# A change to a kernel

A Trainium2 kernel in raw Bass. Each change is traced through the code before it is run; then its result is given, and at the end why.

## The inputs

From the reference program:

~~~python
D_MODEL = 1024
BATCH = 1
SEQ = 256
DEPTH = 2
DEC_BATCH = 1
DEC_SEQ = 512
PAST_LEN = 128
F32 = jnp.float32
NORM_EPS = 1e-6
HEAD_DIM = 64
ROT_DIM = HEAD_DIM // 4
ROPE_THETA = 500000.0
A_PATTERNS = ((128, 1), (512, 4), (2048, 16))
A_GROUPS = len(A_PATTERNS)
A_HEADS = 6
A_WIDTH = A_HEADS * HEAD_DIM
A_QKV = A_GROUPS * A_WIDTH
B_HEADS = 4
B_HEAD_DIM = 128
B_WIDTH = B_HEADS * B_HEAD_DIM
B_CONV = 3
B_CHUNK = 64
C_HEADS = 4
C_QK_DIM = HEAD_DIM
C_V_DIM = 2 * C_QK_DIM
C_QK_WIDTH = C_HEADS * 2 * C_QK_DIM
C_WIDTH = C_HEADS * C_V_DIM
C_QBLK = 128
N_BRANCH = 3
BRANCH_WIDTH = A_WIDTH + B_WIDTH + C_WIDTH
D_FF = -(-8 * D_MODEL // (3 * 256)) * 256
IN_SPLITS = (A_QKV, A_QKV, A_QKV, B_WIDTH, B_WIDTH, B_WIDTH, 4 * B_HEADS,
             C_QK_WIDTH, C_QK_WIDTH, C_WIDTH, N_BRANCH * D_MODEL)
IN_COLS = sum(IN_SPLITS)
IN_OFFSETS = tuple(int(v) for v in np.cumsum(IN_SPLITS)[:-1])
kernel_name = "hybrid_dilated_mlstm_diffattn_encoder"
def setup_inputs(seed: int = 0) -> dict:
    key = jax.random.key(seed)
    ks = jax.random.split(key, 24)
    def nrm(k, shape, scale):
        return jax.random.normal(k, shape, F32) * scale
    def gain(k, shape):
        return 1.0 + 0.05 * jax.random.normal(k, shape, F32)
    forget_mask = jnp.array([0.0, 1.0, 0.0, 1.0], F32)[None, :, None]
    forget_init = jnp.linspace(3.0, 6.0, B_HEADS, dtype=F32)[None, None, :]
    return {
        "x_prompt": nrm(ks[0], (BATCH, SEQ, D_MODEL), 1.0),
        "x_sample": nrm(ks[1], (DEC_BATCH, DEC_SEQ, D_MODEL), 1.0),
        "norm1_g": gain(ks[2], (DEPTH, D_MODEL)),
        "w_in": nrm(ks[3], (DEPTH, D_MODEL, IN_COLS), D_MODEL ** -0.5),
        "a_qn_g": gain(ks[4], (DEPTH, HEAD_DIM)),
        "a_kn_g": gain(ks[5], (DEPTH, HEAD_DIM)),
        "b_conv_w": nrm(ks[6], (DEPTH, B_CONV, B_WIDTH), B_CONV ** -0.5),
        "b_conv_b": nrm(ks[7], (DEPTH, B_WIDTH), 0.02),
        "b_wq": nrm(ks[8], (DEPTH, B_HEADS, B_HEAD_DIM, B_HEAD_DIM), B_HEAD_DIM ** -0.5),
        "b_wk": nrm(ks[9], (DEPTH, B_HEADS, B_HEAD_DIM, B_HEAD_DIM), B_HEAD_DIM ** -0.5),
        "b_gate_bias": nrm(ks[10], (DEPTH, 4, B_HEADS), 0.1) + forget_mask * forget_init,
        "b_hn_g": gain(ks[11], (DEPTH, B_WIDTH)),
        "c_qn_g": gain(ks[12], (DEPTH, C_QK_DIM)),
        "c_kn_g": gain(ks[13], (DEPTH, C_QK_DIM)),
        "c_lambda": nrm(ks[14], (DEPTH, 4, C_QK_DIM), 0.1),
        "c_hn_g": gain(ks[15], (DEPTH, C_V_DIM)),
        "w_branch": nrm(ks[16], (DEPTH, BRANCH_WIDTH, D_MODEL), B_WIDTH ** -0.5),
        "w_out": nrm(ks[17], (DEPTH, D_MODEL, D_MODEL), D_MODEL ** -0.5),
        "norm2_g": gain(ks[18], (DEPTH, D_MODEL)),
        "w_ffn_in": nrm(ks[19], (DEPTH, D_MODEL, 2 * D_FF), D_MODEL ** -0.5),
        "w_ffn_out": nrm(ks[20], (DEPTH, D_FF, D_MODEL), D_FF ** -0.5),
    }
def setup_inputs(seed=0):
    import zlib
    import numpy as np
    out = dict(_drawn_inputs(seed))
    spreads = {}
    factors = {'a_qn_g': 8.0, 'a_kn_g': 8.0}
    for name, (base, spread) in spreads.items():
        noise = np.random.default_rng([zlib.crc32(name.encode()), seed]).standard_normal(out[name].shape)
        drawn = base * np.exp(spread * noise) if base else spread * noise
        out[name] = jnp.asarray(drawn.astype(out[name].dtype))
    for name, factor in factors.items():
        out[name] = (out[name] * factor).astype(out[name].dtype)
    return out
~~~

## The kernel

This version passes the check below. Parts that the changes do not touch are left out, as marked.

~~~python
from contextlib import ExitStack
import concourse.bass as bass
from concourse import mybir
import numpy as np
F32 = mybir.dt.float32
F32R = mybir.dt.float32r
ALU = mybir.AluOpType
ACT = mybir.ActivationFunctionType
AX_X = mybir.AxisListType.X
P = 128
D = 1024
KD = D // P
DEPTH = 2
SEQS = ((0, 2), (2, 4))
NT = 6
TOK = NT * P
HALF_TOK = TOK // 2
BANKS = 3
HALVES = tuple(slice(q * HALF_TOK, (q + 1) * HALF_TOK) for q in range(2))
EPS = 1e-6
HD = 64
# ... lines 22 to 24 left out
A_W = A_H * HD
A_DIL = (1, 4, 16)
B_H = 4
B_W = B_H * P
C_H = 4
C_W = C_H * P
# ... lines 31 to 36 left out
COL_C = COL_BG + 16
COL_GATE = COL_C + 3 * C_W
MIX_ROWS = ((0, 3), (3, 4), (7, 4))
# ... lines 40 to 46 stand in the diff
    chunks = []
    for g in range(A_G):
        for part in range(3):
            col = part * A_G * A_W + g * A_W
            chunks.append(("a", [("in", 2 * j, 2, col, A_W) for j in range(4)]))
    chunks.append(("bc", [("in", 0, 8, COL_B + h * P, P) for h in range(B_H)]))
# ... lines 53 to 73 stand in the diff
def chunk_of(s):
    kind = s[0]
    if kind == "piece":
        return s[1], None
    if kind == "bc":
# ... lines 79 to 93 stand in the diff
        for s, (t0, n) in enumerate(SEQS):
# ... lines 95 to 108 left out
        early = folded > units[u][3][-1]
# ... lines 110 to 120 left out
PREPS, UNITS, A_ORDER = prep_list()
LAST_USE = [1 + max(u for u, x in enumerate(UNITS) if p in x[3]) for p in range(len(PREPS))]
def token_rows(g, s, t, halo):
    t0, n = SEQS[s]
# ... lines 125 to 155 left out
B_UNITS = [(s, h) for s in range(2) for h in range(B_H)]
# ... lines 157 to 172 left out
C_HEADS = [(s, h) for s in (1, 0) for h in range(C_H)]
C_UNITS = [(H, t) for H, (s, h) in enumerate(C_HEADS) for t in range(SEQS[s][1])]
# ... lines 175 to 177 left out
C_FOLDS = [f for H in range(len(C_HEADS)) for f in c_folds(H)]
# ... lines 179 to 181 left out
        slot = []
# ... lines 183 to 216 left out
def side_needs(s):
    kind = s[0]
    if kind == "a_load":
        return ("piece", 3 * PREPS[s[1]][0] + 3, 1) if PREPS[s[1]][0] < 2 else ("bc", 1, 1)
    if kind == "b_rows":
# ... lines 222 to 229 stand in the diff
def tile_of(m):
    return m if m < NT else FFN_TILES[m - NT]
def schedule():
    steps = [("rms", 0), ("first", 0), ("first", 1), ("rms", 1), ("first", 2), ("first", 3), ("norm", 0), ("rms", 2),
             ("first", 4), ("first", 5), ("norm", 1), ("rms", 3), ("first", 6), ("first", 7)]
    for t in range(4):
        steps += [("piece", 0, t), ("norm", t + 2)] + ([("rms", t + 4)] if t < 2 else []) + [("piece", 1, t)]
    steps += [("piece", 0, 4), ("piece", 0, 5), ("piece", 1, 4), ("piece", 1, 5)]
# ... lines 238 to 258 stand in the diff
            continue
        ready = bool(side) and (side_needs(side[0][0]) is None or side_needs(side[0][0]) in gone)
        d = dense[0] if dense else None
        blocked = d is None or (d[0] == "branch" and (
            ("turn", d[1], NT - 1) if d[1] < 2 else ("c_flip", 3 if d[3] else 7)) not in gone) or (
# ... lines 264 to 276 left out
    done = 0
    for i, (t, h) in enumerate(WOUT):
        steps.append(("wout", t, h))
        if (t, h) == (2, 0):
            steps.append(("ffn_split",))
        if done < NT and i >= WOUT.index((FFN_TILES[done], 1)):
            steps.append(("rms", NT + done))
            if done:
                steps.append(("norm", NT + done - 1))
            done += 1
    steps += [("rms", NT + t) for t in range(done, NT)] + [("norm", 2 * NT - 1)]
    return steps
STEPS = schedule()
DENSE = dense_of(STEPS)
INDEX = {s: n for n, s in enumerate(DENSE)}
# ... lines 292 to 298 stand in the diff
HEADS = {s: i for i, s in enumerate([s for s in STAGED if s[0] == "piece" and (
    s[1] % 3 < 2 if s[1] < 9 else s[1] in (C_C, C_C + 1))])}
PLAIN = {s: i for i, s in enumerate([s for s in STAGED if s not in HEADS])}
# ... lines 302 to 304 left out
        before = [s for s in DENSE[DONE_AT[c - 2]:] if chunk_of(s)[0] == c - 1]
        before = [s for s in before if INDEX[s] < min(n for x, n in INDEX.items() if chunk_of(x)[0] == c)]
# ... lines 307 to 313 left out
        self.eng, self.sem, self.n, self.base = eng, sem, 0, 0
# ... lines 315 to 322 left out
def build(nc, io):
    ctx = ExitStack()
    with ctx:
        def sb(name, shape, dt=F32):
            return ctx.enter_context(nc.sbuf_tensor(name, shape, dt))
        def sem(name):
            s = ctx.enter_context(nc.semaphore(name))
            sems.append(s)
            return s
        sems = []
        def dram(name, shape):
            return nc.dram_tensor(name, shape, F32, kind="Internal").ap()
# ... lines 335 to 337 left out
        b_vo = dram("b_vo", (TOK, 2, B_H, P))
        qkv_c = dram("qkv_c", (TOK, 3, C_W))
# ... lines 340 to 346 stand in the diff
        wh, wl = sb("wh", [P, 2, 4, SUB], F32R), sb("wl", [P, 2, 4, SUB], F32R)
        oh, ol = sb("oh", [P, 4, TOK], F32R), sb("ol", [P, 4, TOK], F32R)
        wraw = sb("wraw", [P, RAW, SUB])
        ident = sb("ident", [P, P])
        masks = sb("masks", [P, 8, P])
        rope = sb("rope", [P, 4, 16])
        wide = sb("wide", [P, D])
        stage = sb("stage", [P, SLOTS, 512])
# ... lines 355 to 366 left out
        unit_s = sb("unit_s", [P, 64])
        c_s = sb("c_s", [P, 4, 8])
        c_z = sb("c_z", [P, 3, 4])
        arena_floats = 10496
        arena = sb("arena", [P, arena_floats])
        ps = ctx.enter_context(nc.psum_tensor("ps", [P, 8, 512], F32))
        used = {}
        def area(phase, n):
            at = used.get(phase, 0)
            used[phase] = at + n
            assert at + n <= arena_floats, (phase, at + n)
            return arena[:, at:at + n]
# ... lines 379 to 388 left out
        m_in = area("am", 2 * A_G * OUT_PART).rearrange("p (r g n) -> p r g n", r=2, g=A_G)
# ... lines 390 to 426 stand in the diff
        a_gain_in = sem("a_gain_in")
        gain1_in = sem("gain1_in")
        gain2_in = sem("gain2_in")
        w_in_s = [sem(f"w_loaded{r}") for r in range(RAW)]
        w_hi = sem("w_hi")
        w_lo = sem("w_lo")
        d_done = sem("d_done")
# ... lines 434 to 445 stand in the diff
        a_loaded = [sem(f"a_loaded{i}") for i in range(3)]
        a_edge = sem("a_edge")
        h_sq, h_ss, h_rstd, h_scaled, h_ready = (sem("h_" + x) for x in ("sq", "ss", "rstd", "scaled", "ready"))
# ... lines 449 to 458 left out
        b_conv, b_exp, b_u_s, b_qk, b_qke, b_dg, b_dec, b_sc, b_wt, b_nd, b_h, b_sq, b_ssq, b_rs, b_fin = (
            sem("b_" + x) for x in ("conv", "exp", "u", "qk", "qke", "dg", "dec", "sc", "wt", "nd", "h", "sq",
                                    "ssq", "rs", "fin"))
# ... lines 462 to 467 left out
        c_tr, c_qkt, c_sc, c_mx, c_ex, c_a, c_ptr, c_pt, c_pv, c_ov = (
            sem("c_" + x) for x in ("tr", "qkt", "sc", "mx", "ex", "a", "ptr", "pt",
                                    "pv", "ov"))
        co_sq, co_ss, co_rs, co_n = (sem("co_" + x) for x in ("sq", "ss", "rs", "n"))
        c_fl, c_fhi, c_flo = sem("c_fl"), sem("c_fhi"), sem("c_flo")
        r_hi, r_lo = sem("r_hi"), sem("r_lo")
        x_new = sem("x_new")
# ... lines 475 to 477 left out
        for u, (g, s, t, _) in enumerate(UNITS):
# ... lines 479 to 514 left out
# ... lines 515 to 526 stand in the diff
# ... lines 527 to 542 left out
        with nc.Fori(0, DEPTH) as layer:
            with nc.Block() as block:
# ... lines 545 to 575 left out
                def _(sp):
# ... lines 577 to 619 left out
                    sp.wait_ge(x_saved, 16)
                @block.gpsimd
                def _(pool):
                    def wait_stage(m):
                        for i in range(SLOTS):
# ... lines 625 to 632 stand in the diff
                        else:
                            pool.wait_ge(act_staged, PLAIN[step] + 1)
                        if step[0] == "bg":
# ... lines 636 to 642 stand in the diff
                        else:
# ... lines 644 to 647 left out
                            elif c < C_C:
                                dst = b_vo[rows, c - C_BVO].rearrange("p h e -> p (h e)")
                                src = slot[:, 0:B_W]
# ... lines 651 to 708 stand in the diff
                        r = p % 3
                        if p == 0:
                            pool.wait_ge(n_xn, NT)
                            pool.wait_ge(x_saved, 16)
# ... lines 713 to 802 left out
                    for step in STEPS:
# ... lines 804 to 862 left out
# ... lines 863 to 876 stand in the diff
                def _(act):
# ... lines 878 to 893 left out
                    def rms(m):
                        t = tile_of(m)
                        if m >= NT:
                            act.wait_ge(x_new, WOUT.index((t, 1)) + 1)
                        if m >= 2:
                            act.wait_ge(n_xn, m - 1)
                        s = norm_s[:, m % 2, :]
                        chain.link(act.activation(x_sq, x[:, t, :], ACT.Square, accum_out=s[:, 0:1]))
                        rstd(s[:, 1:2], s[:, 0:1], D).then_inc(n_rstd, 1)
# ... lines 903 to 913 left out
                    def dense(step):
# ... lines 915 to 932 left out
                        elif kind == "bg":
                            dst = stage_slot(step)[0:16, 0:HALF_TOK]
                            act.wait_ge(d_done, n + 1)
                            act.activation(dst, ps_bank(n)[0:16, 0:HALF_TOK], ACT.Copy).then_inc(act_staged, 1)
                        elif kind == "gate":
                            dst = stage_slot(step)[:, 0:HALF_TOK]
                            act.wait_ge(d_done, n + 1)
                            sigmoid(dst, ps_bank(n)[:, 0:HALF_TOK]).then_inc(act_staged, 1)
# ... lines 941 to 953 stand in the diff
# ... lines 954 to 1061 left out
                        elif kind == "c_turn":
# ... lines 1063 to 1065 left out
                            if u == 0:
                                act.wait_ge(b_store, 16 * len(B_UNITS))
                            if u >= 2:
                                act.wait_ge(c_pv, u - 1)
                            act.activation(c_at[:, u % 2, 0:n * P], side[:, AT_TURN:AT_TURN + n * P], ACT.Copy).then_inc(c_pt, 1)
                        elif kind == "c_norm":
# ... lines 1072 to 1078 stand in the diff
                        elif kind == "c_flip":
                            H = step[1]
# ... lines 1081 to 1087 stand in the diff
                            for j in range(4):
                                f_split(0, FFN_SUB0 + j, 0, j)
                    def f_split(i, base, half, j):
                        act.wait_ge(w_in_s[base % RAW], 64 * i + 16 * (base // RAW + 1))
                        act.activation(wh[:, half, j, :], wraw[:, base % RAW, :], ACT.Copy).then_inc(w_hi, 1)
# ... lines 1093 to 1133 left out
                def _(dve):
# ... lines 1135 to 1184 left out
                                          ).then_inc(h_ready, 1)
# ... lines 1186 to 1192 stand in the diff
                        kind = step[0]
                        if step in HEADS:
# ... lines 1195 to 1208 stand in the diff
                                if j:
# ... lines 1210 to 1212 left out
                        elif kind == "turn":
# ... lines 1214 to 1228 stand in the diff
                    def side_step(step):
# ... lines 1230 to 1433 left out
                                                     ).then_inc(c_a, 1)
# ... lines 1435 to 1450 stand in the diff
                            dve.tensor_tensor(o, o, c_hgain[:, :].unsqueeze(1).to_broadcast([P, n, P]), ALU.mult
                                              ).then_inc(co_n, 1)
                        elif kind == "c_flip":
                            H = step[1]
# ... lines 1455 to 1461 stand in the diff
                                f_split(0, FFN_SUB0 + j, 0, j)
                    def f_split(i, base, half, j):
                        dve.wait_ge(w_hi, 12 * i + (base + 1))
                        dve.tensor_tensor(wl[:, half, j, :], wraw[:, base % RAW, :], wh[:, half, j, :].bitcast(F32),
                                          ALU.subtract).then_inc(w_lo, 1)
# ... lines 1467 to 1515 left out
                def _(pe):
# ... lines 1517 to 1527 left out
                    def dense(step):
# ... lines 1529 to 1532 left out
                        if kind == "piece" or kind == "wout":
                            if kind == "piece":
                                c, t = step[1:]
                            else:
                                t, c = step[1], C_OUT + step[2]
                                pe.wait_ge(r_lo, KD if t >= NT // 2 else 2 * KD)
                            w = CHUNKS[c][1][0][4]
                            if c == 0:
                                pe.wait_ge(n_lo, t + 1)
                            for k in range(KD):
# ... lines 1543 to 1547 left out
                                mm = product(bank[:, 0:w], th, tl, bh, bl, k == 0, k == KD - 1)
                            mm.then_inc(d_done, 1)
                        elif kind in ("bc", "bg", "gate", "branch"):
# ... lines 1551 to 1557 stand in the diff
                                else:
                                    pe.wait_ge(c_flo, 4 if step[3] else len(C_HEADS))
# ... lines 1560 to 1597 left out
                    def side_step(step):
# ... lines 1599 to 1687 left out
                        elif kind == "b_out":
# ... lines 1689 to 1702 left out
                            mm.then_inc(b_nd, 1)
                        elif kind == "c_fold":
# ... lines 1705 to 1711 stand in the diff
                                    mm = pe.transpose(side[:, at:at + P], c_in[:, w, t, :], ident[:, :])
                                    at += P
                            mm.then_inc(c_tr, 1)
# ... lines 1715 to 1738 left out
                        elif kind == "c_out":
                            u = step[1]
                            H, t = C_UNITS[u]
                            n = SEQS[C_HEADS[H][0]][1]
# ... lines 1743 to 1749 stand in the diff
                            mm.then_inc(c_pv, 1)
                        elif kind == "c_flip":
# ... lines 1752 to 1761 stand in the diff
# ... lines 1762 to 1821 left out
    arrays, io = {}, {}
# ... lines 1823 to 1826 left out
        io[name] = nc.dram_tensor(f"in_{name}", a.shape, _mybir.dt.from_np(a.dtype), kind="ExternalInput").ap()
    for name, shape in _OUTS:
        io[name] = nc.dram_tensor(f"out_{name}", shape, F32, kind="ExternalOutput").ap()
# ... lines 1830 to 1832 left out
~~~

## The check

Each version is built for the chip and then run in the instruction-level simulator with its race detector on. The run must end, and the outputs must be finite and agree with the reference within bounds. A version can fail by a data race, a semaphore race, a deadlock, NaN or inf, wrong values, a read of memory that it has not written, or a refusal by the build. The simulator fills memory that was never written with NaN and refuses most reads of bytes that still belong to an earlier tile.

## Change 1, to the kernel above

~~~diff
--- before.py
+++ after.py
@@ -40,7 +40,7 @@
 RAW = 3
 SLOTS = 3
 GSLOTS = 5
-PSLOTS = 3
+PSLOTS = 5
 SUB = 1024
 OUT_PART = A_W + 2 * A_H
 def chunk_list():
@@ -53,21 +53,21 @@
     chunks.append(("bg", [("in", 0, 8, COL_BG, 16)]))
     for i in (1, 2):
         chunks.append(("bvo", [("in", 2 * j, 2, COL_B + i * B_W, B_W) for j in range(4)]))
-    gates = [("gate", [("in", 0, 8, COL_GATE + (4 * i + j) * P, P) for j in range(4)]) for i in range(6)]
-    chunks += gates[0:2]
+    gate = lambda b, d: ("in", 0, 8, COL_GATE + (KD * b + d) * P, P)
+    for i in range(2):
+        chunks.append(("gate", [gate(2, 4 * i + j) for j in range(4)]))
     for i in range(3):
         chunks.append(("c", [("in", 2 * j, 2, COL_C + i * C_W, C_W) for j in range(4)]))
-    chunks += gates[2:6]
-    for b, parts in ((0, ((0, 1), (2, 3))), (1, (range(4),)), (2, (range(4),))):
-        for part in parts:
-            chunks.append(("branch", [("branch", *MIX_ROWS[b], 2 * j * P, 2 * P) for j in part]))
+    for b in range(2):
+        for i in range(4):
+            chunks.append(("mix", [gate(b, 2 * i), gate(b, 2 * i + 1), ("branch", *MIX_ROWS[b], 2 * i * P, 2 * P)]))
+    chunks.append(("branch", [("branch", *MIX_ROWS[2], 2 * j * P, 2 * P) for j in range(4)]))
     for h in range(2):
         chunks.append(("out", [("wout", 2 * j, 2, h * 512, 512) for j in range(4)]))
     return chunks
 CHUNKS = chunk_list()
 FIRST_SUB = [sum(len(s) for _, s in CHUNKS[:c]) for c in range(len(CHUNKS) + 1)]
-C_BC, C_BG, C_BVO, C_C, C_BRANCH, C_OUT = 9, 10, 11, 15, 22, 26
-C_GATE = (13, 14, 18, 19, 20, 21)
+C_BC, C_BG, C_BVO, C_GATE, C_C, C_MIX, C_BRANCH, C_OUT = 9, 10, 11, 13, 15, 18, 26, 27
 FFN_SUB0 = FIRST_SUB[-1]
 WOUT = [(3, 0), (4, 0), (3, 1), (4, 1), (5, 0), (5, 1), (0, 0), (0, 1), (1, 0), (2, 0), (1, 1), (2, 1)]
 FFN_TILES = (3, 4, 5, 0, 1, 2)
@@ -79,15 +79,15 @@
         return C_BC, s[1]
     if kind == "bg":
         return C_BG, 0
-    if kind == "gate":
-        return C_GATE[(8 * s[1] + s[2]) // 4], s[2] % 4
-    if kind == "branch":
-        b, j = s[1], s[2] // 2
-        return (C_BRANCH + j // 2, j % 2) if b == 0 else (C_BRANCH + 1 + b, j)
+    if kind in ("gate", "branch"):
+        b, d = s[1:3]
+        if b < 2:
+            return C_MIX + 4 * b + d // 2, d % 2 if kind == "gate" else 2
+        return (C_GATE + d // 4, d % 4) if kind == "gate" else (C_BRANCH, d // 2)
     if kind == "wout":
         return C_OUT + s[2], None
     return None, None
-GAP_A, GAP_B, GAP_C, ROUND = (1, 2, 4, 2.5), (4, 4, 6), 4, 0.45
+GAP_A, GAP_B, GAP_C, ROUND = (1, 2, 4, 2.5), (4, 4, 6), 3.7, 0.45
 def prep_list():
     order, preps, units = [], [], []
     for g in range(A_G):
@@ -222,8 +222,6 @@
         return ("bg", 1)
     if kind == "c_fold":
         return ("piece", C_C + 2, NT - 1)
-    if kind == "c_norm" and s[1] >= 4:
-        return ("c_flip", s[1] - 4)
     return None
 def dense_of(steps):
     return [s for s in steps if s[0] in ("piece", "bc", "bg", "gate", "branch", "turn", "wout")]
@@ -238,21 +236,25 @@
     dense = [("piece", 2, t) for t in range(NT)] + [("piece", c, t) for c in range(3, 9) for t in range(NT)]
     dense += [("bc", h, q) for h in range(B_H) for q in range(2)] + [("bg", q) for q in range(2)]
     dense += [("piece", c, t) for c in range(C_BVO, C_BVO + 2) for t in range(NT)]
-    dense += [("gate", 0, d, q) for d in range(KD) for q in range(2)]
+    dense += [("gate", 2, d, q) for d in range(KD) for q in range(2)]
     dense += [("piece", c, t) for c in range(C_C, C_C + 3) for t in range(NT)]
-    dense += [("gate", b, d, q) for b in (1, 2) for d in range(KD) for q in range(2)]
-    for d in range(KD):
-        dense += [("branch", 0, d, q) for q in range(2)]
-        if d < NT:
-            dense.append(("turn", 1, d))
-        if d + 2 < NT:
-            dense.append(("turn_load", 1, d + 2))
-    dense += [("branch", 1, d, q) for d in range(KD) for q in range(2)]
+    jobs = [(d, q) for d in range(KD) for q in range(2)]
+    for b in range(2):
+        for i in range(len(jobs) + 2):
+            if i < len(jobs):
+                dense.append(("gate", b, *jobs[i]))
+                if b == 1 and i < 2:
+                    for t in range(3 * i, 3 * i + 3):
+                        dense.append(("turn", 1, t))
+                        if t + 2 < NT:
+                            dense.append(("turn_load", 1, t + 2))
+            if i >= 2:
+                dense.append(("branch", b, *jobs[i - 2]))
     dense += [("branch", 2, d, q) for q in (1, 0) for d in range(KD)]
     side, gone, since = side_order(), set(), 0
     flips, normed = list(range(len(C_HEADS))), {}
     while dense or side or flips:
-        if flips and flips[0] in normed and ("gate", 2, KD - 1, 1) in gone and (
+        if flips and flips[0] in normed and ("gate", 1, KD - 1, 1) in gone and ("c_norm", 7) in gone and (
                 len(dense_of(steps)) > normed[flips[0]] or not dense or not side and dense[0] == ("branch", 2, 0, 0)):
             steps.append(("c_flip", flips.pop(0)))
             gone.add(steps[-1])
@@ -292,7 +294,6 @@
 DONE_AT = [1 + max(n for s, n in INDEX.items() if chunk_of(s)[0] == c) for c in range(len(CHUNKS))]
 STAGED = [s for s in DENSE if s[0] in ("piece", "bc", "bg", "gate")]
 STAGE = {s: m for m, s in enumerate(STAGED)}
-FLIP_BANK = [s for s in STEPS if s[0] in ("c_fold", "c_flip")]
 MIXES = {s: i for i, s in enumerate([s for s in DENSE if s[0] == "branch"])}
 MIX_LAST = len(MIXES) - 2 * KD
 MIX_LIST = list(MIXES)
@@ -340,7 +341,7 @@
         o_tok = dram("o_tok", (TOK, B_W))
         gates_b = dram("gates_b", (16, TOK))
         nmx_d = dram("nmx_d", (2, B_H, TOK))
-        gate_t = dram("gate_t", (3, D, TOK))
+        gate_t = dram("gate_t", (D, TOK))
         mix_t = dram("mix_t", (D, TOK))
         x_save = dram("x_save", (TOK, D))
         xh, xl = sb("xh", [P, KD, TOK], F32R), sb("xl", [P, KD, TOK], F32R)
@@ -390,37 +391,41 @@
         m_w = area("am", 64)
         m_sc = area("am", A_G * A_W).rearrange("p (g h c) -> p g h c", g=A_G, h=A_H)
         m_o = area("am", 2 * A_W).rearrange("p (r n) -> p r n", r=2)
-        b_w = area("b", 2 * B_W).rearrange("p (i h e) -> p i h e", i=2, h=B_H)
-        b_u = area("b", 4 * P)
-        b_q = area("b", 4 * P)
-        b_k = area("b", 4 * P)
-        b_c = area("b", 4 * P + 2)
         b_hg = area("b", B_W)
         b_g = area("b", 48).rearrange("p (d t h) -> p d t h", d=2, t=NT)
         b_fl = area("b", 48).rearrange("p (d t h) -> p d t h", d=2, t=NT)
         b_t = area("b", 4 * P)
         b_v = area("b", 4 * (P + 1)).rearrange("p (t e) -> p t e", t=4)
         b_og = area("b", 4 * P).rearrange("p (t e) -> p t e", t=4)
+        b_o = area("b", 4 * P).rearrange("p (t e) -> p t e", t=4)
+        early = used["bg"] = used["b"]
+        b_w = area("b", 2 * B_W).rearrange("p (i h e) -> p i h e", i=2, h=B_H)
+        b_u = area("b", 4 * P)
+        b_q = area("b", 4 * P)
+        b_k = area("b", 4 * P)
+        b_c = area("b", 4 * P + 2)
         b_d = area("b", 2 * 10 * P).rearrange("p (d n) -> p d n", d=2)
-        b_o = area("b", 4 * P).rearrange("p (t e) -> p t e", t=4)
         b_nb = area("b", 2 * 2 * 4 * P).rearrange("p (r d n) -> p r d n", r=2, d=2)
         nmx = area("bg", 2 * TOK).rearrange("p (d n) -> p d n", d=2)
         g_li = area("bg", 2 * TOK).rearrange("p (d n) -> p d n", d=2)
         g_lf = area("bg", 2 * TOK).rearrange("p (d n) -> p d n", d=2)
         g_f = area("bg", 2 * TOK).rearrange("p (d n) -> p d n", d=2)
         g_zero = area("bg", 4 * P)
-        c_v = area("c", 2 * 4 * P).rearrange("p (r t n) -> p r t n", r=2, t=4)
-        c_qt = area("c", 2 * 4 * P).rearrange("p (r n) -> p r n", r=2)
-        c_kt = area("c", 2 * 4 * P).rearrange("p (r n) -> p r n", r=2)
-        c_e = area("c", 2 * 2 * 4 * P).rearrange("p (r m n) -> p r m n", r=2, m=2)
-        c_at = area("c", 2 * 4 * P).rearrange("p (r n) -> p r n", r=2)
-        c_tmp = area("c", C_W)
-        c_o = area("c", 4 * 4 * P).rearrange("p (r t n) -> p r t n", r=4, t=4)
-        c_in_at = area("c", 2 * 4 * P)
-        c_in = c_in_at.rearrange("p (i t n) -> p i t n", i=2, t=4)
-        stage_rows = stage[:, :, :].rearrange("p r n -> p (r n)")
-        gated = [stage_rows[:, i * HALF_TOK:(i + 1) * HALF_TOK] for i in range(GSLOTS - 1)] + [area("c", HALF_TOK)]
-        part_mix = [c_in_at[:, 0:HALF_TOK], c_in_at[:, 512:512 + HALF_TOK], area("c", HALF_TOK)]
+        def at(first, n):
+            assert first + n <= arena_floats
+            return arena[:, first:first + n]
+        c_v = at(early, 2 * 4 * P).rearrange("p (r t n) -> p r t n", r=2, t=4)
+        c_qt = at(early + 1024, 2 * 4 * P).rearrange("p (r n) -> p r n", r=2)
+        c_kt = at(early + 2048, 2 * 4 * P).rearrange("p (r n) -> p r n", r=2)
+        first_o = [512 * h for h in range(4)] + [2048, 2304, early + 3072, 10240]
+        assert 2560 <= early and early + 3072 + 256 <= NT * D
+        c_o = [at(first_o[H], SEQS[s_][1] * P).rearrange("p (t n) -> p t n", n=P) for H, (s_, h) in enumerate(C_HEADS)]
+        c_e = at(NT * D, 2 * 2 * 4 * P).rearrange("p (r m n) -> p r m n", r=2, m=2)
+        c_at = at(NT * D + 2048, 2 * 4 * P).rearrange("p (r n) -> p r n", r=2)
+        c_in = at(NT * D + 3072, 2 * 4 * P).rearrange("p (i t n) -> p i t n", i=2, t=4)
+        gated = [at(NT * D + i * HALF_TOK, HALF_TOK) for i in range(GSLOTS)]
+        part_mix = [at(NT * D + (GSLOTS + i) * HALF_TOK, HALF_TOK) for i in range(PSLOTS)]
+        assert NT * D + (GSLOTS + PSLOTS) * HALF_TOK <= 10240
         turn_in = wide[:, :].rearrange("p (r n) -> p r n", r=2)
         side = ps[:, BANKS:8, :].rearrange("p b n -> p (b n)")
         const_in = sem("const_in")
@@ -434,12 +439,11 @@
         act_staged = sem("act_staged")
         mixed = sem("mixed")
         stored = [sem(f"stored{i}") for i in range(SLOTS)]
-        mix_stored = [sem(f"mix_stored{i}") for i in range(GSLOTS)]
         gate_in = [sem(f"gate_in{i}") for i in range(GSLOTS)]
         part_in = [sem(f"part_in{i}") for i in range(PSLOTS)]
         act_c, dve_c = sem("act_chain"), sem("dve_chain")
         n_rstd, n_xn, n_tr, n_hi, n_lo = (sem(x) for x in ("n_rstd", "n_xn", "n_tr", "n_hi", "n_lo"))
-        x_saved, x_back = sem("x_saved"), sem("x_back")
+        x_saved, x_back = sem("x_saved"), [sem(f"x_back{i}") for i in range(2)]
         t_in = [sem(f"t_in{i}") for i in range(2)]
         t_hi = sem("t_hi")
         t_lo = sem("t_lo")
@@ -515,12 +519,8 @@
         def unit_out(u):
             return 1536 if len(UNITS[u][3]) == 2 else 1024
         AT_TURN, AT_OUT, AT_FOLD = 1024, 1536, 2048
-        def flip_bank_free(eng, step):
-            before = [s[0] for s in FLIP_BANK[:FLIP_BANK.index(step)]]
-            if "c_fold" in before:
-                eng.wait_ge(c_qkt, before.count("c_fold"))
-            if "c_flip" in before:
-                eng.wait_ge(c_flo, before.count("c_flip"))
+        def flip_bank(H):
+            return side[:, 512 * (H % 4):512 * (H % 4 + 1)]
         def mix_rows(hi, d):
             return (xh if hi else xl)[:, d, :] if d < 4 else (oh if hi else ol)[:, d - 4, :]
         def ps_bank(n):
@@ -625,8 +625,12 @@
                             cnt = (m + SLOTS - i) // SLOTS
                             if cnt:
                                 pool.wait_ge(stored[i], 16 * cnt)
+                    def stage_stored(m):
+                        pool.wait_ge(stored[m % SLOTS], 16 * (m // SLOTS + 1))
                     def store_staged(step):
                         m = STAGE[step]
+                        if step[0] == "gate" and step[1] < 2:
+                            return
                         slot = stage[:, m % SLOTS, :]
                         if step in HEADS:
                             pool.wait_ge(h_ready, HEADS[step] + 1)
@@ -636,7 +640,7 @@
                             dst, src = gates_b[:, HALVES[step[1]]], slot[0:16, 0:HALF_TOK]
                         elif step[0] == "gate":
                             _, b, d, q = step
-                            dst, src = gate_t[b, d * P:(d + 1) * P, HALVES[q]], slot[:, 0:HALF_TOK]
+                            dst, src = gate_t[d * P:(d + 1) * P, HALVES[q]], slot[:, 0:HALF_TOK]
                         elif step[0] == "bc":
                             _, h, q = step
                             dst, src = conv_in[h * P:(h + 1) * P, HALVES[q]], slot[:, 0:HALF_TOK]
@@ -651,58 +655,55 @@
                             else:
                                 dst, src = qkv_c[rows, c - C_C, :], slot[:, 0:C_W]
                         pool.dma_start(dst, src).then_inc(stored[m % SLOTS], 16)
-                        if m == len(STAGED) - 1:
-                            wait_stage(m)
-                            for i in range(GSLOTS - 1):
-                                load_gate(i)
-                    def wait_mix_stored(i):
-                        pool.wait_ge(mix_stored[i % GSLOTS], 16 * (i // GSLOTS + 1))
-                    def load_gate(i):
-                        _, b, d, q = MIX_LIST[i]
-                        if i - GSLOTS >= MIX_LAST:
-                            pool.wait_ge(r_lo, i - GSLOTS - MIX_LAST + 1)
-                        elif i >= GSLOTS:
-                            wait_mix_stored(i - GSLOTS)
-                        elif i == GSLOTS - 1:
-                            pool.wait_ge(b_dec, len(B_UNITS))
-                        pool.dma_start(gated[i % GSLOTS], gate_t[b, d * P:(d + 1) * P, HALVES[q]]
-                                       ).then_inc(gate_in[i % GSLOTS], 16)
+                    def load_gate(j):
+                        _, b, d, q = MIX_LIST[MIX_LAST + j]
+                        if j >= GSLOTS:
+                            pool.wait_ge(r_lo, j - GSLOTS + 1)
+                        pool.dma_start(gated[j % GSLOTS], gate_t[d * P:(d + 1) * P, HALVES[q]]).then_inc(gate_in[j % GSLOTS], 16)
                     def load_part(j):
                         _, b, d, q = MIX_LIST[MIX_LAST + j]
-                        if j < 2:
-                            pool.wait_ge(c_tr, len(C_FOLDS))
                         if j >= PSLOTS:
                             pool.wait_ge(mixed, MIX_LAST + j - PSLOTS + 1)
-                        wait_mix_stored(MIXES["branch", 1, d, q])
+                        stage_stored(STAGE["gate", 1, d, q])
                         pool.dma_start(part_mix[j % PSLOTS], mix_t[d * P:(d + 1) * P, HALVES[q]]
                                        ).then_inc(part_in[j % PSLOTS], 16)
+                    def first_gates():
+                        stage_stored(STAGE["gate", 2, KD - 1, 1])
+                        pool.wait_ge(c_tr, len(C_FOLDS))
+                        pool.wait_ge(c_ptr, len(C_UNITS))
+                        pool.wait_ge(c_pv, len(C_UNITS))
+                        for j in range(GSLOTS):
+                            load_gate(j)
+                    parts = []
+                    def first_parts(ready):
+                        while len(parts) < PSLOTS and 2 * len(parts) + 1 <= ready:
+                            load_part(len(parts))
+                            parts.append(ready)
                     def mix(step):
                         _, b, d, q = step
                         i = MIXES[step]
-                        if b == 2 and i == MIX_LAST:
-                            for r in range(PSLOTS - 1):
-                                load_part(r)
-                            pool.wait_ge(d_done, INDEX["turn", 1, NT - 1] + 1)
-                            pool.dma_start(wide[:, :], io["norm2_g"][layer].partition_broadcast(P)
-                                           ).then_inc(gain2_in, 16)
-                        if i + GSLOTS - 1 < len(MIXES):
-                            load_gate(i + GSLOTS - 1)
+                        pool.wait_ge(mixed, i + 1)
                         if b < 2:
-                            pool.wait_ge(mixed, i + 1)
+                            m = STAGE["gate", b, d, q]
                             if b:
-                                wait_mix_stored(MIXES["branch", 0, d, q])
+                                stage_stored(STAGE["gate", 0, d, q])
                             add = {"accum_op": ALU.add} if b else {}
-                            pool.dma_start(mix_t[d * P:(d + 1) * P, HALVES[q]], gated[i % GSLOTS], **add
-                                           ).then_inc(mix_stored[i % GSLOTS], 16)
+                            pool.dma_start(mix_t[d * P:(d + 1) * P, HALVES[q]], stage[:, m % SLOTS, 0:HALF_TOK], **add
+                                           ).then_inc(stored[m % SLOTS], 16)
+                            if b and STEPS.index(("c_norm", 7)) < STEPS.index(step):
+                                first_parts(i - 2 * KD - 2)
                             return
                         j = i - MIX_LAST
-                        if j + PSLOTS - 1 < 2 * KD:
-                            load_part(j + PSLOTS - 1)
-                        if KD <= j < KD + NT:
-                            t = FFN_TILES[j - KD]
-                            if j == KD:
-                                pool.wait_ge(c_flo, len(C_HEADS))
-                            pool.dma_start(x[:, t, :], x_save[t * P:(t + 1) * P, :]).then_inc(x_back, 16)
+                        if j == 0:
+                            first_parts(2 * KD)
+                            pool.wait_ge(c_flo, len(C_HEADS))
+                        if j + PSLOTS < 2 * KD:
+                            load_part(j + PSLOTS)
+                        if 1 <= j and j - 1 + GSLOTS < 2 * KD:
+                            load_gate(j - 1 + GSLOTS)
+                        if j < NT:
+                            t = FFN_TILES[j]
+                            pool.dma_start(x[:, t, :], x_save[t * P:(t + 1) * P, :]).then_inc(x_back[j // 3], 16)
                     loads = [0, 0, 0]
                     def load_prep(p):
                         g, s, tq, tk = PREPS[p]
@@ -863,14 +864,20 @@
                         elif kind == "c_out":
                             if step[1] in C_LAST and C_LAST.index(step[1]) + 2 < len(C_HEADS):
                                 load_cv(C_LAST.index(step[1]) + 2)
+                        elif kind == "c_norm" and step[1] + 1 == len(C_HEADS):
+                            first_gates()
                         elif kind == "turn_load":
                             load_turn(*step[1:])
+                        elif kind == "turn" and step[1:] == (1, NT - 1):
+                            pool.wait_ge(d_done, INDEX["turn", 1, NT - 1] + 1)
+                            pool.dma_start(wide[:, :], io["norm2_g"][layer].partition_broadcast(P)
+                                           ).then_inc(gain2_in, 16)
                     for sem_, total in [(a_loaded[i], loads[i]) for i in range(3)] + [
                             (m_loaded[0], NT // 2), (m_loaded[1], NT // 2), (bg_in, 4),
                             (b_cin, len(B_UNITS)), (b_win, 3), (b_nbin[0], len(B_UNITS) // 2), (b_nbin[1], len(B_UNITS) // 2), (b_vin, 2 * len(B_UNITS)), (b_store, len(B_UNITS)),
                             (c_lamin, 1), (c_lin, 2 * len(C_HEADS)), (c_vin[0], 4), (c_vin[1], 4), (t_in[0], NT // 2), (t_in[1], NT // 2),
-                            (gain2_in, 1), (x_back, NT)] + [
-                            (s_, (len(MIXES) - i + GSLOTS - 1) // GSLOTS) for i, s_ in enumerate(gate_in)] + [
+                            (gain2_in, 1), (x_back[0], 3), (x_back[1], 3)] + [
+                            (s_, (2 * KD - i + GSLOTS - 1) // GSLOTS) for i, s_ in enumerate(gate_in)] + [
                             (s_, (2 * KD - i + PSLOTS - 1) // PSLOTS) for i, s_ in enumerate(part_in)]:
                         pool.wait_ge(sem_, 16 * total)
                 @block.scalar
@@ -941,13 +948,13 @@
                         elif kind == "branch" and step[1] == 2:
                             i = MIXES[step]
                             act.wait_ge(mixed, i + 1)
-                            act.activation(mix_rows(True, step[2])[:, HALVES[step[3]]], gated[i % GSLOTS], ACT.Copy
+                            act.activation(mix_rows(True, step[2])[:, HALVES[step[3]]], gated[(i - MIX_LAST) % GSLOTS], ACT.Copy
                                            ).then_inc(r_hi, 1)
                         elif kind == "turn":
                             _, b, t = step
                             k = MIX_ROWS[b][1]
                             act.wait_ge(d_done, n + 1)
-                            act.activation((xh if b == 1 else oh)[:, 0:k, t * P:(t + 1) * P],
+                            act.activation(oh[:, 0:k, t * P:(t + 1) * P],
                                            ps_bank(n)[:, 0:k * P].rearrange("p (k n) -> p k n", k=k),
                                            ACT.Copy).then_inc(t_hi, 1)
                     def side_step(step):
@@ -1072,7 +1079,7 @@
                             H = step[1]
                             n = SEQS[C_HEADS[H][0]][1]
                             act.wait_ge(c_ov, H + 1)
-                            act.activation(c_tmp[:, 0:n * P], c_o[:, H % 4, 0:n, :].rearrange("p t e -> p (t e)"), ACT.Square
+                            act.activation(side[:, AT_OUT:AT_OUT + n * P], c_o[H].rearrange("p t e -> p (t e)"), ACT.Square
                                            ).then_inc(co_sq, 1)
                             act.wait_ge(co_ss, H + 1)
                             rstd(unit_s[:, 52:52 + n], unit_s[:, 48:48 + n], P).then_inc(co_rs, 1)
@@ -1081,7 +1088,7 @@
                             s, h = C_HEADS[H]
                             t0, n = SEQS[s]
                             act.wait_ge(c_fl, H + 1)
-                            act.activation(xh[:, 4 + h, t0 * P:(t0 + n) * P], side[:, AT_FOLD:AT_FOLD + n * P], ACT.Copy
+                            act.activation(xh[:, 4 + h, t0 * P:(t0 + n) * P], flip_bank(H)[:, 0:n * P], ACT.Copy
                                            ).then_inc(c_fhi, 1)
                         elif kind == "ffn_split":
                             act.wait_ge(d_done, INDEX["wout", FFN_TILES[-1], 0] + 1)
@@ -1186,7 +1193,7 @@
                     def rest_of_mix(j):
                         _, b, d, q = MIX_LIST[MIX_LAST + j]
                         dve.wait_ge(r_hi, j + 1)
-                        dve.tensor_tensor(mix_rows(False, d)[:, HALVES[q]], gated[(MIX_LAST + j) % GSLOTS],
+                        dve.tensor_tensor(mix_rows(False, d)[:, HALVES[q]], gated[j % GSLOTS],
                                           mix_rows(True, d)[:, HALVES[q]].bitcast(F32), ALU.subtract).then_inc(r_lo, 1)
                     def dense(step):
                         n = INDEX[step]
@@ -1195,14 +1202,19 @@
                             normed_heads(step, ps_bank(n))
                         elif kind == "branch":
                             i = MIXES[step]
-                            e = gated[i % GSLOTS]
-                            dve.wait_ge(gate_in[i % GSLOTS], 16 * (i // GSLOTS + 1))
+                            j = i - MIX_LAST
+                            if j < 0:
+                                g = ("gate", *step[1:])
+                                e = stage[:, STAGE[g] % SLOTS, 0:HALF_TOK]
+                                dve.wait_ge(act_staged, PLAIN[g] + 1)
+                            else:
+                                e = gated[j % GSLOTS]
+                                dve.wait_ge(gate_in[j % GSLOTS], 16 * (j // GSLOTS + 1))
                             dve.wait_ge(d_done, n + 1)
                             ins = dve.tensor_tensor(e, ps_bank(n)[:, 0:HALF_TOK], e, ALU.mult)
-                            if i < MIX_LAST:
+                            if j < 0:
                                 ins.then_inc(mixed, 1)
                             else:
-                                j = i - MIX_LAST
                                 chain.link(ins)
                                 dve.wait_ge(part_in[j % PSLOTS], 16 * (j // PSLOTS + 1))
                                 dve.tensor_tensor(e, e, part_mix[j % PSLOTS], ALU.add).then_inc(mixed, 1)
@@ -1214,15 +1226,14 @@
                             _, b, t = step
                             k = MIX_ROWS[b][1]
                             dve.wait_ge(t_hi, NT * b + t + 1)
-                            hi, lo = (xh, xl) if b == 1 else (oh, ol)
-                            dve.tensor_tensor(lo[:, 0:k, t * P:(t + 1) * P],
+                            dve.tensor_tensor(ol[:, 0:k, t * P:(t + 1) * P],
                                               ps_bank(n)[:, 0:k * P].rearrange("p (k n) -> p k n", k=k),
-                                              hi[:, 0:k, t * P:(t + 1) * P].bitcast(F32), ALU.subtract
+                                              oh[:, 0:k, t * P:(t + 1) * P].bitcast(F32), ALU.subtract
                                               ).then_inc(t_lo, 1)
                         elif kind == "wout":
                             _, t, h = step
-                            if (t, h) == WOUT[0]:
-                                dve.wait_ge(x_back, 16 * NT)
+                            if h == 0 and t in FFN_TILES[0:NT:3]:
+                                dve.wait_ge(x_back[FFN_TILES.index(t) // 3], 16 * 3)
                             dve.wait_ge(d_done, n + 1)
                             xx = x[:, t, h * 512:(h + 1) * 512]
                             dve.tensor_tensor(xx, ps_bank(n), xx, ALU.add).then_inc(x_new, 1)
@@ -1435,16 +1446,14 @@
                         elif kind == "c_norm":
                             H = step[1]
                             n = SEQS[C_HEADS[H][0]][1]
-                            o = c_o[:, H % 4, 0:n, :]
+                            o = c_o[H]
                             spread = lambda v: v.unsqueeze(2).to_broadcast([P, n, P])
                             dve.wait_ge(c_pv, C_LAST[H] + 1)
-                            if H >= 4:
-                                dve.wait_ge(c_fl, H - 3)
                             chain.link(dve.reciprocal(unit_s[:, 44:44 + n], c_z[:, H % 3, 0:n]))
                             dve.tensor_tensor(o, side[:, AT_OUT:AT_OUT + n * P].rearrange("p (t e) -> p t e", t=n),
                                               spread(unit_s[:, 44:44 + n]), ALU.mult).then_inc(c_ov, 1)
                             dve.wait_ge(co_sq, H + 1)
-                            dve.tensor_reduce(unit_s[:, 48:48 + n], c_tmp[:, 0:n * P].rearrange("p (h e) -> p h e", e=P), AX_X,
+                            dve.tensor_reduce(unit_s[:, 48:48 + n], side[:, AT_OUT:AT_OUT + n * P].rearrange("p (h e) -> p h e", e=P), AX_X,
                                               ALU.add).then_inc(co_ss, 1)
                             dve.wait_ge(co_rs, H + 1)
                             chain.link(dve.tensor_tensor(o, o, spread(unit_s[:, 52:52 + n]), ALU.mult))
@@ -1455,7 +1464,7 @@
                             s, h = C_HEADS[H]
                             t0, n = SEQS[s]
                             dve.wait_ge(c_fhi, H + 1)
-                            dve.tensor_tensor(xl[:, 4 + h, t0 * P:(t0 + n) * P], side[:, AT_FOLD:AT_FOLD + n * P],
+                            dve.tensor_tensor(xl[:, 4 + h, t0 * P:(t0 + n) * P], flip_bank(H)[:, 0:n * P],
                                               xh[:, 4 + h, t0 * P:(t0 + n) * P].bitcast(F32), ALU.subtract).then_inc(c_flo, 1)
                         elif kind == "ffn_split":
                             for j in range(4):
@@ -1551,7 +1560,7 @@
                             c, j = chunk_of(step)
                             src, at, w = (xh, xl), 0, CHUNKS[c][1][j][4]
                             if kind == "branch":
-                                src = ((oh, ol), (xh, xl), (xh[:, 4:8, :], xl[:, 4:8, :]))[step[1]]
+                                src = (oh, ol) if step[1] < 2 else (xh[:, 4:8, :], xl[:, 4:8, :])
                                 at = P * (step[2] % 2)
                                 if step[1] < 2:
                                     pe.wait_ge(t_lo, NT * (step[1] + 1))
@@ -1705,7 +1714,9 @@
                             _, H, part = step
                             n = SEQS[C_HEADS[H][0]][1]
                             pe.wait_ge(c_lin, 32 * (H + 1))
-                            flip_bank_free(pe, step)
+                            i = C_FOLDS.index(step)
+                            if i:
+                                pe.wait_ge(c_qkt, i)
                             at = AT_FOLD
                             for w in ((0,), (1,), (0, 1))[part]:
                                 for t in range(n):
@@ -1743,7 +1754,7 @@
                             pe.wait_ge(c_pt, u + 1)
                             pe.wait_ge(c_vin[H % 2], 16 * (H // 2 + 1))
                             if H and t == 0:
-                                pe.wait_ge(c_ov, H)
+                                pe.wait_ge(co_ss, H)
                             for i in range(n):
                                 mm = pe.matmul(side[:, AT_OUT + t * P:AT_OUT + (t + 1) * P], c_at[:, u % 2, i * P:(i + 1) * P],
                                                c_v[:, H % 2, i, :], start=(i == 0), stop=(i == n - 1))
@@ -1752,10 +1763,14 @@
                             H = step[1]
                             n = SEQS[C_HEADS[H][0]][1]
                             pe.wait_ge(co_n, H + 1)
-                            flip_bank_free(pe, step)
+                            if H == 0:
+                                pe.wait_ge(c_ex, 2 * len(C_UNITS))
+                                pe.wait_ge(c_pt, len(C_UNITS))
+                                pe.wait_ge(co_ss, len(C_HEADS))
+                            if H >= 4:
+                                pe.wait_ge(c_flo, H - 3)
                             for t in range(n):
-                                mm = pe.transpose(side[:, AT_FOLD + t * P:AT_FOLD + (t + 1) * P], c_o[:, H % 4, t, :],
-                                                  ident[:, :])
+                                mm = pe.transpose(flip_bank(H)[:, t * P:(t + 1) * P], c_o[H][:, t, :], ident[:, :])
                             mm.then_inc(c_fl, 1)
                     for step in STEPS:
                         if step[0] == "norm":
~~~

### Trace

1. Diff, in order.
   - PSLOTS goes 3→5.
   - `chunk_list`, the `C_*` indices and `chunk_of` gain eight "mix" chunks (two gate subs, one branch sub).
   - GAP_C is 3.7.
   - The `c_norm` side need goes.
   - Dense order becomes gate job i with branch job i-2; all branch-1 turns come early; flips wait for `c_norm 7`.
   - `gate_t` shrinks to one branch.
   - The arena is re-laid for b, bg, c, gated and part_mix; `c_o` gets eight places.
   - `mix_stored` goes and `x_back` becomes two semaphores.
   - `flip_bank` uses side banks 0-3.
   - Pool gets `first_gates`, `first_parts`, a new `mix` and an earlier gain2 load.
   - ACT and DVE: turns go to oh/ol, gates 0 and 1 are consumed in `stage`, the square goes to PSUM at AT_OUT.
   - PE: fold, out and flip waits change.

2. Chunks. Old sub count: 36+4+1+8+24+12+12+8 = 105. New: 36+4+1+8+8+12+24+4+8 = 105, so `FFN_SUB0` and its residue mod RAW do not move. Indices: gate 13-14, c 15-17, mix 18-25, branch 26, out 27-28, matching the constants. Sub widths: gate 8*128 = 1024; branch 4*256 = 1024 or 3*256 = 768. Branch 0, d=3 gives chunk 19, sub 2, `at` = 128. All fit.

3. Could lagged branches need three chunks in the two halves of wh? One chunk holds four jobs. Gate jobs 4,5 of the next chunk run before branch jobs 2,3 of this one, so two chunks are live. In the steady state (c = 20, 21, 24, 25) the `before` list for chunk c is gate 2, branch 0, gate 3, branch 1 of chunk c-1: four places for three subs. At the b=0/b=1 seam, branches 14 and 15 finish before gate(1,0,0). For chunk 26 there are six places for four subs. Closed.

4. Stage ring, SLOTS=3. Gate m needs slot m%3, whose former owner is m-3. Branch for m-3 stands after gate m-1, ahead of gate m, and its DMA increments `stored[m % SLOTS]` by 16. Pool skips gates 0/1 in `store_staged`, so each m still has exactly one store. DVE waits `act_staged, PLAIN[g] + 1`, multiplies in place and increments `mixed`; Pool waits `mixed, i + 1` before the DMA. Branch 1's accumulating DMA waits `stage_stored(STAGE["gate", 0, d, q])`, so the read-modify-write does not overlap the plain write; the Trainium skill's DMA page requires that completion wait.

5. `first_gates` waits only for the last branch-2 gate's store. Could another slot's store be in flight, given that the DMA page says completion is not FIFO? Eighteen C pieces follow in the same ring; staging them reuses the slots, and Pool waits for each before storing. That orders the two other stores before `c_norm 7`, assuming the unprinted slot-acquire keeps its stored wait. Closed on that reading.

6. Arena, in floats. b_hg 512, b_g 48, b_fl 48, b_t 512, b_v 516, b_og 512, b_o 512 give early = 2660. b continues: b_w to 3684, b_u 4196, b_q 4708, b_k 5220, b_c 5734, b_d 8294, b_nb 10342, under 10496. bg: 2660+6144+512 = 9316. c_v 2660-3684, c_qt to 4708, c_kt to 5732; c_o[6] 5732-5988, under 6144. c_e 6144-8192, c_at to 9216, c_in to 10240. c_o[7] 10240-10496. gated 6144-8064, part_mix 8064-9984. Asserts hold.

7. Overlaps. c_v, c_qt, c_kt cover the same b tensors as before. c_e now covers b_d; PE score work of C follows all PE work of B in issue order, and the page on TensorE gives matmul completion in program order. c_at keeps `b_store` for all units. c_o follows c_pv, which follows c_pt and hence `b_store`. bg now reaches b_nb (8294-9316); b_nb is loaded from nmx_d after the gate scan, but whether the last g_f reader precedes it lies in lines left out. It remains a residual doubt.

8. gated over c_e and c_at: `c_ptr` and `c_pv` are waited for all units. part_mix over c_at and c_in: the same waits plus `c_tr` precede it on Pool. x_back overwrites the arena below 6144: `c_flo, len(C_HEADS)` stands at j=0, after all c_o reads.

9. Part loads: i=19 gives ready = 1, so part 0 (job 1) may load while stores up to job 3 are issued; `stage_stored` covers job 1. Branch 1's last step, i=31, gives ready = 13, enough for all five before branch-2 j=0. Then load_part(5) reuses slot 0 after mixed. Last load is 15 at j=10. Gates: j=1 loads 5 with `r_lo >= 1`; last at j=11. End totals for 16 loads over 5 slots are 4,3,3,3,3, agreeing.

10. Could Pool block on c_flo at j=0 while branch steps starve? c_flip 7 needs one dense step after its norm, or less. Five gates and five parts are already loaded, and flips need nothing later from Pool. It proceeds.

11. oh reuse. Turn 1 writes oh after branch 0. ACT waits the turn's d_done, after all PE reads of branch 0. Branch 1 waits `t_lo, NT * 2`. Branch-2 outputs to oh and xh[0:4] follow all gates and branch 1. Flips write xh[4:8] only after gate(1,7,1) in PE order. The gain2 load waits for the last turn's d_done, so wide is free.

12. PSUM. AT_OUT = 1536 is one whole side bank. DVE reads it, c_ov, ACT writes the fp32 square, co_sq, DVE reduces, co_ss; PE's next head waits `co_ss, H`. One writer or reader at a time; ACT fp32 writes and DVE reads of PSUM are legal. The removed c_fl wait guarded the four-slot c_o, now eight places.

13. Flips use banks 0-3 of side. H=0 waits c_ex 2 per unit, c_pt, co_ss 8; H>=4 waits `c_flo, H - 3`. c_e has two maps, so 2 increments per unit is consistent, though the increment is unprinted. Later FFN use follows PE's c_flo waits.

14. x_back: tiles 3,4,5 on semaphore 0 and 0,1,2 on 1, each 48. wout (3,0) and (0,0) wait in DVE order ahead of 4, 5, 1 and 2. Closed.

15. No fault is shown. The riskiest new access is the in-place gate product in `stage`, closed by `act_staged`, `mixed` and `stored`. The b_nb/bg overlap and c_ex count are the remaining doubts. The forecast is a pass.

Verdict before the run: it passes the check (chance of passing: 77 in 100).

### Result

The version failed with a data race.

~~~text
RaceCondition: Single-core race (core 0)
WRITE(wh) without proper synchronization with prior op READ(wh) which is PE instruction #5293, but this WRITE is only synchronized with PE instructions through #5290.
Prior Instruction I-12838 :  PE Matmult out=[dt.float32@ps_set+1024:[[4096, 128], [1, 512]]] in=[dt.float32r@wh_set:[[8192, 128], [1, 512]], dt.float32r@xl_set+128:[[6144, 128], [1, 128]]] start_tensor_calc=False stop_tensor_calc=False tile_size=(128, 128) tile_position=(0, 0) 
Current Instruction I-3810 : ACT Activation wait:S[w_loaded0]>=576 out=[dt.float32r@wh_set:[[8192, 128], [1, 1024]]] in=[dt.float32@wraw_set:[[3072, 128], [1, 1024]], 0, 1, 0] func=ActivationFunctionType.Copy  update:S[w_hi]++1
~~~

## Trying a fix

ACT's wait `w_loaded0` >= 576 is 16 * (105 // 3 + 1): `f_split(0, FFN_SUB0, 0, 0)`, issued by `ffn_split` into wh half 0. The unfinished PE read takes wh from offset 0, 512 wide, with `xl` at 128: likely ("wout", 1, 1), since `ffn_split` waits only for ("wout", 2, 0) and (1, 1), (2, 1) follow. Chunks likely alternate halves by parity. With `C_OUT` moved from 26 to 27, output chunk 28 (h = 1) occupies half 0. The line `C_OUT = ... 27`, from 29 chunks, set it off. A repair must make `C_OUT` even again. Waiting for (2, 1) instead would make DVE hold back ("norm", 9). Splitting the last branch chunk in two restores parity without changing the 105 subs.

~~~diff
--- before.py
+++ after.py
@@ -62,5 +62,6 @@
         for i in range(4):
             chunks.append(("mix", [gate(b, 2 * i), gate(b, 2 * i + 1), ("branch", *MIX_ROWS[b], 2 * i * P, 2 * P)]))
-    chunks.append(("branch", [("branch", *MIX_ROWS[2], 2 * j * P, 2 * P) for j in range(4)]))
+    for part in ((0, 1), (2, 3)):
+        chunks.append(("branch", [("branch", *MIX_ROWS[2], 2 * j * P, 2 * P) for j in part]))
     for h in range(2):
         chunks.append(("out", [("wout", 2 * j, 2, h * 512, 512) for j in range(4)]))
@@ -68,5 +69,5 @@
 CHUNKS = chunk_list()
 FIRST_SUB = [sum(len(s) for _, s in CHUNKS[:c]) for c in range(len(CHUNKS) + 1)]
-C_BC, C_BG, C_BVO, C_GATE, C_C, C_MIX, C_BRANCH, C_OUT = 9, 10, 11, 13, 15, 18, 26, 27
+C_BC, C_BG, C_BVO, C_GATE, C_C, C_MIX, C_BRANCH, C_OUT = 9, 10, 11, 13, 15, 18, 26, 28
 FFN_SUB0 = FIRST_SUB[-1]
 WOUT = [(3, 0), (4, 0), (3, 1), (4, 1), (5, 0), (5, 1), (0, 0), (0, 1), (1, 0), (2, 0), (1, 1), (2, 1)]
@@ -84,5 +85,5 @@
         if b < 2:
             return C_MIX + 4 * b + d // 2, d % 2 if kind == "gate" else 2
-        return (C_GATE + d // 4, d % 4) if kind == "gate" else (C_BRANCH, d // 2)
+        return (C_GATE + d // 4, d % 4) if kind == "gate" else (C_BRANCH + d // 4, d // 2 % 2)
     if kind == "wout":
         return C_OUT + s[2], None
~~~

Output chunks become 28 and 29, so h = 0 holds half 0 and the existing `ffn_split` wait covers its last reader. `FFN_SUB0` stays 105. Chunk 27 has four earlier jobs for two subs, chunk 28 has four for four, and chunk 29 keeps the two `wout` jobs. Two-sub chunks existed in the passing kernel. The left-out split placement is a small risk; a later fault, perhaps in the FFN or the arena overlap, is a larger one. Chance of passing: 77 in 100.

The patched version passed the check.

The pass confirms that even `C_OUT` closes the race; the patched version was not run on a chip. It cures the fault. Both halves now hold branch chunks until ("branch", 2, 3, 0), so the h = 0 split likely gets four overlapping jobs instead of sixteen. "A repair must make `C_OUT` even again" is false: changing the half `ffn_split` fills, together with the later readers of that half, could also do, and with h = 0 in half 1 the wait for (2, 0) could stay. Half parity and split placement were guesses at left-out lines.

## Why change 1 failed

The deciding rule comes from the code and the message: a sub of `wh` may be overwritten only after its last reader, in whichever half the chunk count places it. Before the change, the even `C_OUT` put h = 0 in half 0, so the wait for (2, 0) covered that reader. A chip is exposed too: the Trainium skill's overview calls unsynchronised access by independent engines a real hazard.

The trace in hindsight. Step 2 stopped short. Its sentence "so `FFN_SUB0` and its residue mod RAW do not move" is true, but it does not settle which half of `wh` each chunk takes. It compared the sub counts, not the chunk counts or the parity of `C_OUT`. The diff prints 26 becoming 27, `wh` is declared `[P, 2, 4, SUB]`, and `ffn_split` prints its fixed half and its wait. Given alternating halves, which only left-out lines fix, the order in `WOUT` was enough to find the race.

No step visited `ffn_split`, so step 15's "No fault is shown" and its list of remaining doubts were wrong. Step 13's "Later FFN use follows PE's c_flo waits" looked only at PSUM. The patched version passed with the arena layout and the `c_ex` count of that list untouched.

Step 8 also errs: `gated` (6144 to 8064) lies wholly inside `c_e`, while `part_mix` (8064 to 9984) covers the end of `c_e`, `c_at` and part of `c_in`. The waits quoted there still cover these.

To carry over. When a change alters the number of chunks in a double-buffered weight stream, recompute the buffer half of every later chunk. Check each hard-coded half and its wait against the last reader of that half, even if the total of sub-loads is unchanged.
